# A change to a kernel

A Trainium2 kernel in raw Bass. Each change is traced through the code before it is run; then its result is given, and at the end why.

## The inputs

From the reference program:

~~~python
D_MODEL = 1024
BATCH = 1
SEQ = 512
DEPTH = 1
DEC_BATCH = 1
DEC_SEQ = 32
PAST_LEN = 256
CHUNK = 64
N_META = 16
ROPE_THETA = 500000.0
EPS = 1e-6
QBLOCK = 128
A_HEADS = 8
A_NOPE = 64
A_ROPE = 32
A_V = 64
A_QRANK = 256
A_KVRANK = 128
A_SCALE = (A_NOPE + A_ROPE) ** -0.5
B_HEADS = 8
B_HEAD_DIM = 64
B_ROT = B_HEAD_DIM // 4
B_SCALE = B_HEAD_DIM ** -0.5
IDX_HEADS = 8
IDX_DIM = 64
IDX_ROT = IDX_DIM // 4
IDX_TOPK = 256
IDX_W_SCALE = (IDX_HEADS * IDX_DIM) ** -0.5
PEER_HEADS = 8
PEER_DKEY = 128
N_KEYS = 128
N_EXPERTS = N_KEYS * N_KEYS
PEER_TOPK = 16
PEER_BLOCK = 256
IN_SPLITS = (A_QRANK, A_KVRANK, A_ROPE, B_HEADS * B_HEAD_DIM, B_HEAD_DIM, B_HEAD_DIM,
             IDX_HEADS * IDX_DIM, IDX_HEADS, IDX_DIM, D_MODEL, D_MODEL)
IN_COLS = A_QRANK + A_KVRANK + A_ROPE + B_HEADS * B_HEAD_DIM + 2 * B_HEAD_DIM + IDX_HEADS * IDX_DIM + IDX_HEADS + IDX_DIM + 2 * D_MODEL
kernel_name = 'hybrid_mla_dsa_peer_stream_step'
~~~

The reference program's inputs, by name, type and shape:

~~~text
x_prompt: float32 [1, 512, 1024]
x_sample: float32 [1, 32, 1024]
cache_a_latent: float32 [1, 1, 256, 128]
cache_a_kpe: float32 [1, 1, 256, 32]
cache_b_k: float32 [1, 1, 256, 64]
cache_b_v: float32 [1, 1, 256, 64]
cache_b_idx_k: float32 [1, 1, 256, 64]
meta_tokens: float32 [16, 1024]
ln1_g: float32 [1, 1024]
w_in: float32 [1, 1024, 3688]
a_q_norm_g: float32 [1, 256]
a_kv_norm_g: float32 [1, 128]
a_w_uq: float32 [1, 256, 768]
a_w_ukv: float32 [1, 128, 1024]
a_qk_g: float32 [1, 2, 96]
b_qk_g: float32 [1, 2, 64]
w_o_a: float32 [1, 512, 1024]
w_o_b: float32 [1, 512, 1024]
w_out: float32 [1, 1024, 1024]
ln2_g: float32 [1, 1024]
peer_wq: float32 [1, 1024, 1024]
peer_subkeys: float32 [1, 8, 2, 128, 64]
peer_u: float32 [1, 16384, 1024]
peer_v: float32 [1, 16384, 1024]
~~~

## The kernel

This version passes the check below. Parts that the changes do not touch are left out, as marked.

~~~python
import itertools
import numpy as np
import concourse.bass as bass
from concourse import mybir
F32 = mybir.dt.float32
F32R = mybir.dt.float32r
BF16 = mybir.dt.bfloat16
U32 = mybir.dt.uint32
ALU = mybir.AluOpType
ACT = mybir.ActivationFunctionType
AX_X = mybir.AxisListType.X
P = 128
D = 1024
DC = D // P
SEQ, DEC, META, PAST = 512, 32, 16, 256
TOK = SEQ + DEC + META
NQ = SEQ + DEC
NT = 5
KEYS = META + SEQ + PAST + DEC
KPROMPT = META + SEQ
# ... lines 21 to 25 left out
H = 8
# ... lines 27 to 46 left out
PH = 8
TOPE = 16
SLOTS = PH * TOPE
# ... lines 50 to 66 left out
def rows_of(t):
    return P if t < 4 else DEC + META
def queries_of(t):
    return P if t < 4 else DEC
def key_columns(t):
    if t < 4:
        return [(0, P, META + P * t)]
    if t == 4:
        return [(0, DEC, KSAMPLE), (DEC, META, 0)]
# ... lines 76 to 78 left out
        self.nc, self.at = nc, at
# ... lines 80 to 86 left out
class Chain:
    def __init__(self, eng):
        self.eng, self.n = eng, {}
    def __call__(self, ins, sem):
        ins.then_inc(sem, 1)
        self.n[sem.name] = self.n.get(sem.name, 0) + 1
# ... lines 93 to 102 left out
def project(nc, io, m, sem):
# ... lines 104 to 138 left out
    with psum("ps_x", [P, DC, P]) as ps_x, psum("ps_pj", [P, 2, 512]) as ps_pj, \
# ... lines 140 to 190 left out
        def _(sp):
            sp.dma_start(x2[0][0:DEC, :], io.x_sample[:, :]).then_inc(s_x[0], 16)
            sp.dma_start(x2[0][DEC:DEC + META, :], io.meta_tokens[:, :]).then_inc(s_x[0], 16)
# ... lines 194 to 212 left out
            for n, t in enumerate(FIRST):
                sp.wait_ge(s_norm, n + 1)
                buf = pr[n]
                for dst, c0, w in OUT_COLS:
                    if t < 4:
                        sp.dma_start(io.new_p[dst][META + P * t:META + P * (t + 1), :],
                                     buf[:, c0:c0 + w]).then_inc(s_out[n], 16)
                    else:
                        sp.dma_start(io.new_s[dst][:, :], buf[0:DEC, c0:c0 + w]).then_inc(s_out[n], 16)
                        sp.dma_start(io.new_p[dst][0:META, :],
                                     buf[DEC:DEC + META, c0:c0 + w]).then_inc(s_out[n], 16)
# ... lines 224 to 226 left out
        def _(pool):
            nc.gpsimd.memset(ident[:, :], 0.0).then_inc(s_ident, 1)
            pool.wait_ge(s_ident, 1)
            nc.gpsimd.affine_select(out=ident[:, :], in_=ident[:, :], compare_op=ALU.not_equal, fill=1.0,
                                    base=0, pattern=[[-1, P]], channel_multiplier=1).then_inc(s_ident, 1)
            nc.gpsimd.memset(m.wide_h[:, :, P + DEC + META:], 0.0).then_inc(s_pad, 1)
        @block.scalar
        def _(act):
# ... lines 235 to 243 left out
            def proj_out(t, c):
# ... lines 245 to 248 left out
                else:
                    for a in range(2):
                        ins = nc.scalar.copy(pr[nth[t]][0:DEC + META, PJ * (c + a):PJ * (c + a + 1)],
                                             ps_pj[2 * DEC * a:2 * DEC * a + DEC + META, n % 2, 0:PJ])
                ins.then_inc(s_pr, 1)
            def tr_out(key):
                t, kind, g = key
                n = index[key]
# ... lines 257 to 266 left out
                for r0, nr, k0 in key_columns(t):
                    if kind == "pair" and g == 2:
                        moves.append((m.bik_at(k0, nr), bank[:, 0, r0:r0 + nr]))
                    if kind == "k":
                        moves.append((m.kt_at(k0, nr)[0:AQK, 4 * g:4 * g + 4], bank[0:AQK, :, r0:r0 + nr]))
                nq = queries_of(t)
                if kind == "pair" and g < 2:
                    moves.append((b_of(t)[:, 4 * g:4 * g + 4, 0:nq], bank[:, :, 0:nq]))
                if kind == "q":
                    moves.append((q_of(t)[0:AQK, 4 * g:4 * g + 4, 0:nq], bank[0:AQK, :, 0:nq]))
# ... lines 277 to 473 left out
        def _(pe):
# ... lines 475 to 502 left out
            def turn(key):
                t, kind, g = key
                n = index[key]
# ... lines 506 to 522 left out
            def turns(t, kind):
                for g in range(3 if kind == "pair" else 2):
                    turn((t, kind, g))
# ... lines 526 to 555 left out
            up(5, "kv")
            pe.wait_ge(s_ident, 2)
            x_transposes(4)
            x_transposes(0)
            up(6, "kv")
            projection(0, 0)
            turns(5, "k")
            projection(4, 0)
            turns(6, "k")
            projection(4, 2)
            turn((4, "lat", 0))
            projection(0, 1)
            up(4, "q")
            up(4, "kv")
            turn((0, "lat", 0))
            turns(4, "pair")
            up(0, "q")
            up(0, "kv")
            projection(0, 2)
            turns(4, "q")
            projection(0, 3)
            turns(4, "k")
            turns(0, "q")
            turns(0, "k")
            gate(0)
            turns(0, "pair")
            gate(1)
    m.from_project = {
        "win": [Carried(s, 16) for s in s_win], "proj": Carried(s_proj, len(quarters)), "pr": Carried(s_pr, len(quarters)),
        "mm": Carried(s_mm, len(halves)), "xs": Carried(s_xs, 2), "lat": Carried(s_lat, 2), "norm": Carried(s_norm, 2),
    }
ORDER = (4, 0, 1, 2, 3)
GROUP = 32
GROUPS = P // GROUP
SG = SLOTS // GROUPS
PH2 = PH // GROUPS
BLOCKS = [(i, g) for i, t in enumerate(ORDER) for g in range(GROUPS if t < 4 else 1)]
NB = len(BLOCKS)
NCOL = NB * SG
RING = 9
DRING = 4
KEEP = 32
LAG = 3
LATE = 5
AFTER_TILE = 9
CHOICE_AT = 11
FIRST_AT = (0, TOPE // 2, TOPE)
QD = D // GROUPS
WRING = 4
UNITS = 3 * H
U = 2
PASSES = [(0, 1), (2,), (3,), (4,)]
NP = len(PASSES)
CHUNKS = 3 * DC + DC + PH + 1
PARTS = 11
NSUMS = 3 + NPAIR + 3 * H
S_Q = 3 + H + 1
S_R = S_Q + H
S_K = S_R + H
SETTLE = 4
START = SETTLE + 28
FEW = PAST + DEC
FEW_AT = (0, 3, 8, 15, 27, 34)
CUBE = 0.044715
TANH = float(np.sqrt(2.0 / np.pi))
def first_block(i):
    return BLOCKS.index((i, 0))
def blocks_of(i):
    return [n for n, b in enumerate(BLOCKS) if b[0] == i]
def blocks_through(p):
    return sum(b[0] <= PASSES[p][-1] for b in BLOCKS)
class Ticks:
    def __init__(self, p):
        self.units = UNITS
        self.turn = U * self.units + 6
        self.mix = self.turn + 2
        self.out = self.mix + DC + 1
        self.res = self.out + 4
        self.rows = self.res + 2
        self.ask = self.rows + 2
# ... lines 636 to 688 stand in the diff
STEPS = {}
def ticks_at(b):
    p, k = b // SLOTS + 1, b % SLOTS
    if p >= NP:
        return 0
    if p not in STEPS:
        STEPS[p] = spread_steps(p)
    return STEPS[p][k]
def places(nc, m):
    pl = Plan(nc, m.mid)
    m.buf_q = pl("bufq", [P, H, P])
    m.buf_b = pl("bufb", [P, H, P])
    m.free = pl.at
    m.vm = pl("vm", [P, 2, H * AV])
    m.bias_a = pl("biasA", [P, KPROMPT])
    m.bias_b = pl("biasB", [P, KPROMPT])
    m.buf_h = pl("bufh", [P, DC, P])
    m.oab = pl("oab", [P, 2, H * AV])
    m.qh = pl("qh", [P, PH, P])
    scored_at = pl.at
    m.score = pl("score", [P, KPROMPT])
    m.rel = pl("rel", [P, 2, KPROMPT])
    m.logit = pl("logit", [P, 2, KPROMPT])
    m.prob = pl("prob", [P, 2, KPROMPT])
    m.prob_t = pl("probT", [P, 2, 4, P])
    m.early = pl("early", [P, H, META])
    m.early_t = pl("earlyT", [P, P])
    second = Plan(nc, scored_at)
    m.out_b = [second(f"outb{k}", [P, D]) for k in range(DC // 2)]
    m.qh0 = second("qh0", [P, PH, DEC])
    m.sc0 = second("sc0", [P, 1, PH2, 2, NKEY])
    assert second.at <= pl.at
    m.best = pl("best", [P, 8])
    m.mx = pl("mx", [P, 2, 2])
    m.total = pl("total", [P, 2, H])
    m.inv = pl("inv", [P, H])
    m.sg = pl("sg", [P, 2, DC, P])
    m.part = pl("part", [P, 2, P + DEC])
    m.xb = [pl(f"xb{i}", [P, D]) for i in range(2)]
    m.hrows = [pl(f"hrows{i}", [P, D]) for i in range(2)]
    m.st = pl("st", [P, 2, 4])
    m.px = pl("px", [P, 4])
    m.pst = pl("pst", [P, 3, NSUMS])
    m.inv_n = pl("invn", [P, NSUMS])
    m.wch = [pl(f"wch{i}", [P, D]) for i in range(WRING)]
    m.sc = pl("sc", [P, GROUPS, PH2, 2, NKEY])
    m.work = pl("work", [P, 2 * NKEY])
    m.cand = pl("cand", [P, PH2, TOPE * TOPE])
    m.top = pl("top", [P, PH2, TOPE])
    m.val = pl("val", [P, PH2, 2, TOPE])
    m.ind = pl("ind", [P, PH2, 2, TOPE], U32)
    m.pos = pl("pos", [P, PH2, TOPE], U32)
    m.posb = pl("posb", [P, 2, SG], U32)
    m.posf = pl("posf", [P, 2, SG])
    m.indf = pl("indf", [P, PH2, 2, TOPE])
    m.num = pl("num", [P, TOPE])
    m.pick = pl("pick", [P, 2, SG])
    m.ssum = pl("ssum", [P, 2, PH2])
    m.index = pl("index", [P, 2, SG])
    m.half_w = pl("halfw", [P, 2, SG])
    m.sel = pl("sel", [P, GROUP])
    m.rep = pl("rep", [P, GROUPS, GROUP])
    m.dots = pl("dots", [P, KEEP])
    m.cube = pl("cube", [P, KEEP])
    m.arg = pl("arg", [P, KEEP])
    m.lead = pl("lead", [P, KEEP])
    m.tan = pl("tan", [P, KEEP])
    m.weight = pl("weight", [P, KEEP])
    m.diag = pl("diag", [P, DRING, GROUP])
    m.yo = pl("yo", [P, 2, QD])
    m.rows = [pl(f"rows{i}", [P, 2, D]) for i in range(RING)]
    assert pl.at <= m.end, (pl.at, m.end)
    m.ring = pl.at - RING * 2 * D * 4
    m.late = pl.at - (RING - LATE) * 2 * D * 4
    first = Plan(nc, m.ring)
    m.buf_q0 = first("bufq0", [P, H, DEC])
    m.buf_b0 = first("bufb0", [P, H, DEC])
    m.wide_ot = first("wideot", [P, 2, 4, P + DEC])
    first.at += 6144 + 4 * DC * (P + DEC)
    m.wide_sg = first("widesg", [P, 2, DC, P + DEC])
# ... lines 769 to 772 left out
    first.at = max(first.at, m.late)
# ... lines 774 to 778 left out
def stream(nc, io, m, sem):
# ... lines 780 to 797 left out
    xb, hrows, st, wch, sc, work, cand, top, val = m.xb, m.hrows, m.st, m.wch, m.sc, m.work, m.cand, m.top, m.val
    ind, pos, posb, posf, indf, num, pick, ssum = m.ind, m.pos, m.posb, m.posf, m.indf, m.num, m.pick, m.ssum
    index, half_w, sel, rep, dots, cube, arg, lead = m.index, m.half_w, m.sel, m.rep, m.dots, m.cube, m.arg, m.lead
    tan, weight, diag, yo, rows = m.tan, m.weight, m.diag, m.yo, m.rows
# ... lines 802 to 820 left out
    few_q = m.work[:, :]
# ... lines 822 to 847 left out
    def keys(i):
        return META + P * (tile(i) + 1) if tile(i) < 4 else PAST + DEC
    def chunks(i):
        return [(META + P * j, P, j) for j in range(tile(i) + 1)]
# ... lines 852 to 858 left out
    def wide(i):
        return keys(i) > 512
    def scored(i, u):
        q, nk = queries(i), keys(i)
        if wide(i):
            return ps_f[0:q, 0:2, 0:nk // 2]
        return ps_f[0:q, u % 2, 0:nk]
    def earlies(i, u):
        return 2 * (i - 1) + (u - H) // H
    def shaped(i, buf):
        q, nk = queries(i), keys(i)
        x = buf[0:q, 0:nk]
        return x.rearrange("p (a k) -> p a k", a=2) if wide(i) else x
# ... lines 872 to 899 left out
    K_AT = Q_AT + PH
# ... lines 901 to 904 left out
    loads = [(p, j) for p in range(NP)
             for j in (list(range(J_AT, V_AT + 1)) + list(range(K_AT)) if p
                       else list(range(2 * SOON, O_AT)) + [Q_AT + c for c in ASK_RING])]
# ... lines 908 to 915 left out
    def asked_before(p):
        return 3 + PH * (p - 1)
    def gates_of(p):
        return range(0 if p else SOON, DC)
    def gate_at(p, k):
        n = 6 if p else 9
        j, r = divmod(k, n)
        return (gates_of(p)[j], 0 if r == n // 3 else 1) if 0 <= j < len(gates_of(p)) and r in (n // 3, 2 * n // 3) else None
    def tanh_at(p, k):
        n = 6 if p else 9
        j, r = divmod(k, n)
# ... lines 927 to 930 left out
    with psum("ps_h", [P, D]) as ps_h, psum("ps_v", [P, QD]) as ps_v, \
# ... lines 932 to 1035 left out
        def _(sp):
# ... lines 1037 to 1041 left out
            def load_gate(p, n):
                j, a = divmod(n, 2)
# ... lines 1044 to 1052 left out
            for p, members in enumerate(PASSES):
                if p:
# ... lines 1055 to 1074 left out
                    for dst, c0, w in OUT_COLS:
                        sp.dma_start(io.new_p[dst][META + P * t:META + P * (t + 1), :], pr[:, c0:c0 + w]).then_inc(s_new, 16)
# ... lines 1077 to 1084 left out
                if p:
# ... lines 1086 to 1089 left out
                    for n in range(PH):
# ... lines 1091 to 1113 left out
        def _(pool):
            nc.gpsimd.memset(vm[:, :, :], 0.0).then_inc(s_zero, 1)
            nc.gpsimd.iota(num[:, :], [[1, TOPE]], base=0, channel_multiplier=0,
                           allow_small_or_imprecise_dtypes=True).then_inc(s_num, 1)
            pool.wait_ge(s_zero, 1)
            for h in range(H):
                here, cols = slice(META * h, META * (h + 1)), slice(AV * h, AV * (h + 1))
                pool.dma_start(vm[here, 0, cols], m.va_of(4)[DEC:DEC + META, h, :]).then_inc(s_vm, 16)
                pool.dma_start(vm[here, 1, cols], m.vb_of(4)[DEC:DEC + META, :]).then_inc(s_vm, 16)
            for c in range(NCOL):
# ... lines 1124 to 1133 left out
                pool.indirect_dma_start(rows[c % RING][:, :, :].rearrange("p a d -> p (a d)"), None,
                                        io.peer_uv[:, :], at).then_inc(s_uv[c % RING], 16)
        @block.tensor
        def _(pe):
# ... lines 1138 to 1157 left out
            def row(bank, n, r):
# ... lines 1159 to 1161 left out
            def spread_gains(i):
                pe.wait_ge(s_ht, 2 * (i - 1))
                for n in range(GAINS // P):
                    ins = row(n // 4, n % 4, DC + n)
                ins.then_inc(s_gb, 1)
            def spread_ln2():
                for n in range(DC):
                    ins = row(3 + n // 4, n % 4, n)
# ... lines 1170 to 1206 left out
            def scores(i, u):
                kind, h = unit(u)
                q, nk = queries(i), keys(i)
# ... lines 1210 to 1212 left out
                back = 1 if wide(i) else 2
# ... lines 1214 to 1219 left out
                if kind == "mla":
                    left, right = buf_q[0:AQK, h, 0:q], m.kt_of(0)[0:AQK, h, 0:nk]
                elif kind == "dsa":
                    left, right = buf_b[0:HD, h, 0:q], m.bik_of(0)[0:HD, 0:nk]
                else:
                    left, right = buf_b[HD:P, h, 0:q], m.bik_of(0)[HD:P, 0:nk]
                if wide(i):
                    for a in range(2):
                        ins = nc.tensor.matmul(ps_f[0:q, a, 0:nk // 2], left, right[:, nk // 2 * a:nk // 2 * (a + 1)],
                                               start=True, stop=True)
                else:
                    ins = nc.tensor.matmul(ps_f[0:q, u % 2, 0:nk], left, right, start=True, stop=True)
                ins.then_inc(s_score, 1)
            def turn(i, u):
# ... lines 1234 to 1240 left out
                for j, (c, r, _) in enumerate(chunks(i)):
# ... lines 1242 to 1253 left out
            def values(i, u):
# ... lines 1255 to 1258 left out
                if h == 0:
# ... lines 1260 to 1264 left out
                    nc.tensor.matmul(ps_f[:, 4, :], vm[0:META, 0, AV:AV + P], vm[0:META, 0, :], start=True, stop=False)
                for j, (c, r, row) in enumerate(chunks(i)):
                    ins = nc.tensor.matmul(ps_f[0:q, 4, AV * h:AV * (h + 1)], prob_t[a % 2][0:r, j, 0:q],
                                           value(kind, h, r, row), start=False, stop=False)
# ... lines 1269 to 1302 left out
            def few_values(n):
                pe.wait_ge(s_fptc, n + 1)
                for j, (c, r, row) in enumerate(few_chunks):
                    first, final = j == 0, j == len(few_chunks) - 1
                    if n >= 2:
                        ins = nc.tensor.matmul(few_valued()[:, n, :], few_t[n % 2][0:r, j, :], m.vb_of(row)[0:r, :],
                                               start=first, stop=final)
                        continue
                    for a in range(GROUPS):
                        ins = nc.tensor.matmul(few_valued()[GROUP * a:GROUP * (a + 1), n, :],
                                               few_t[n % 2][0:r, j, GROUP * a:GROUP * (a + 1)],
                                               m.va_of(row)[0:r, GROUPS * n + a, :], start=first, stop=final)
# ... lines 1315 to 1397 left out
            def tile_ask(n):
                if n == 0:
                    pe.wait_ge(s_h2, 4)
                for c in range(DC):
# ... lines 1402 to 1404 left out
                    if n == PH - 1 and c in ASK_RING:
# ... lines 1406 to 1415 left out
            def ask(p, n):
# ... lines 1417 to 1426 left out
            def key_scores(p, i, g, heads=range(PH2)):
# ... lines 1428 to 1435 left out
                w = (keyq if p else key0).rearrange("p (h k) -> p h k", h=PH)
# ... lines 1437 to 1466 left out
            def tile_queries():
# ... lines 1468 to 1474 left out
                for n in range(4, PH):
# ... lines 1476 to 1482 left out
            def front(p):
                at, members = Ticks(p), PASSES[p]
                def due(k, lag, low=0):
                    w = (k - lag) // U
                    u = w % UNITS
                    return (members[-1], u) if k >= lag and (k - lag) % U == 0 and w < at.units and u >= low else None
                for k in range(-at.base, at.all):
                    x, i = k + START - SETTLE, members[0]
# ... lines 1491 to 1513 left out
                    if x := due(k, 3, H):
                        turn(*x)
                    if x := gate_at(p, k):
                        gate(p, *x)
                    if p == 0:
# ... lines 1519 to 1529 left out
                        if k == at.turn - 1:
                            few_turn_out()
                    if k == at.turn:
                        turn_out(members[-1])
                    if at.mix <= k < at.mix + DC:
                        blend(p, k - at.mix)
# ... lines 1536 to 1541 left out
                    if k == at.res:
                        spread_ln2()
                    if k == at.rows:
                        for i in members:
                            turn_rows(i)
                    if at.ask <= k < at.ask + PH:
                        ask(p, k - at.ask)
                    if k == at.key or k == at.key + 1:
                        for i in members:
                            for g in range(len(blocks_of(i))):
                                if (g >= 2) == (k == at.key + 1):
# ... lines 1553 to 1576 left out
            def mix(c):
                n, k = c // SG, c % SG
                pe.wait_ge(s_diag, c + 1)
                for a in range(GROUPS):
                    ins = nc.tensor.matmul(ps_v[GROUP * a:GROUP * (a + 1), :], diag[:, c % DRING, :],
                                           rows[c % RING][:, 1, QD * a:QD * (a + 1)], start=False, stop=(k == SG - 1))
# ... lines 1583 to 1586 left out
            for b in range(NCOL + LAG):
                if b % SLOTS == 0 and b // SLOTS + 1 < NP:
                    ahead = front(b // SLOTS + 1)
                if b >= LAG:
                    if (b - LAG) % SG == 0:
                        residual((b - LAG) // SG)
                    mix(b - LAG)
# ... lines 1594 to 1601 left out
        def _(act):
# ... lines 1603 to 1639 left out
            def pairs_out(p, i):
# ... lines 1641 to 1643 left out
                for g in range(3):
# ... lines 1645 to 1648 left out
                    else:
                        nc.scalar.copy(m.bik_at(META + P * tile(i), P), ps_f[:, 2, 0:P]).then_inc(s_pairc, 1)
            def heads_made(p, i):
                for half in range(2):
                    act.wait_ge(s_key[half], blocks_through(p - 1) + 1)
                for n, bank in enumerate((3, 4, 0, 1)):
                    act.wait_ge(s_qkt, 4 * (i - 2) + n + 1)
                    g = n % 2
                    dst = buf_q[0:AQK, 4 * g:4 * g + 4, :] if n < 2 else m.kt_at(META + P * tile(i), P)[0:AQK, 4 * g:4 * g + 4, :]
                    nc.scalar.copy(dst, ps_f[0:AQK, bank, :].rearrange("p (j k) -> p j k", j=4)).then_inc(s_qkc, 1)
            def relu(i, u):
                q, nk = queries(i), keys(i)
                x = H * (i - 1) + u
                act.wait_ge(s_score, UNITS * (i - 1) + u + 1)
# ... lines 1663 to 1665 left out
            def exponential(i, u):
                kind, h = unit(u)
                q, nk = queries(i), keys(i)
# ... lines 1669 to 1675 left out
                nc.scalar.activation(prob[a % 2][0:q, 0:nk], logit[a % 2][0:q, 0:nk], ACT.Exp,
                                     bias=mx[0:q, a % 2, 1:2], scale=-1.0, accum_out=total[0:q, x, h:h + 1]).then_inc(s_prob, 1)
            def turned_out(i, u):
                a = tile_unit(i, u)
                q = queries(i)
                bl = chunks(i)
# ... lines 1682 to 1688 left out
                nc.scalar.copy(early[:, u % H, :], prob[a % 2][:, 0:META]).then_inc(s_pm, 1)
# ... lines 1690 to 1776 left out
            def front(p):
                at, members = Ticks(p), PASSES[p]
                def due(k, lag, low=0, high=UNITS):
                    w = (k - lag) // U
                    u = w % UNITS
                    here = k >= lag and (k - lag) % U == 0 and w < at.units and low <= u < high
                    return (members[-1], u) if here else None
                for k in range(-at.base, at.all):
                    x, i = k + START - SETTLE, members[0]
# ... lines 1786 to 1812 left out
                    if (x := tanh_at(p, k)) is not None:
                        tanh_gates(p, x)
                    if p == 0:
# ... lines 1816 to 1824 left out
                        if k == at.turn:
                            few_heads_out()
                    if k == at.turn + 1:
# ... lines 1828 to 1833 left out
                    if k == at.res:
                        for i in members:
                            root(i)
                    if k == at.rows + 1:
                        for i in members:
                            columns(p, i)
                    if at.ask + 1 <= k < at.ask + 1 + PH:
                        asked(p, k - at.ask - 1)
                    if k == at.key + 1 or k == at.key + 2:
                        for i in members:
                            for g in range(len(blocks_of(i))):
                                if i and (g >= 2) == (k == at.key + 2):
# ... lines 1846 to 1917 left out
        def _(dve):
# ... lines 1919 to 1931 left out
            def x_columns(p, i):
                if p >= 2:
                    last_w = Q_AT + PH - 1
                    dve.wait_ge(s_wu[slot_of(p - 1, last_w)], uses_of(p - 1, last_w))
                else:
                    dve.wait_ge(s_tile_ask.sem, s_tile_ask.upto(PH))
# ... lines 1938 to 2010 left out
            def index_unit(i, u):
                q, nk = queries(i), keys(i)
# ... lines 2013 to 2015 left out
                if u == 0:
                    step(v.tensor_scalar(score[0:q, 0:nk], rel[x % 2][0:q, 0:nk], w, None, ALU.mult), s_acc)
                else:
                    step(v.scalar_tensor_tensor(out=score[0:q, 0:nk], in0=rel[x % 2][0:q, 0:nk], scalar=w,
                                                in1=score[0:q, 0:nk], op0=ALU.mult, op1=ALU.add), s_acc)
            def hide_ahead(i):
                nk = keys(i)
                if tile(i) < 4:
                    step(v.memset(score[0:CHUNK, nk - CHUNK:nk], NEG), s_step)
            def choose_some(i, h):
                q, nk = queries(i), keys(i)
                kept = score[0:q, 0:nk]
# ... lines 2028 to 2031 left out
            def hide_unchosen(i):
                q, nk = queries(i), keys(i)
                step(v.tensor_scalar(bias_b[0:q, 0:nk], score[0:q, 0:nk], SEEN, HIDE, ALU.is_gt, ALU.mult), s_step)
                if tile(i) < 4:
                    step(v.tensor_tensor(bias_b[0:q, 0:nk], bias_b[0:q, 0:nk], bias_a[0:q, KPROMPT - nk:], ALU.add),
                         s_step)
            def logits(i, u):
                kind, h = unit(u)
                q, nk = queries(i), keys(i)
# ... lines 2041 to 2043 left out
                else:
                    bias = shaped(i, bias_a[:, KPROMPT - nk:] if tile(i) < 4 else bias_a[:, :])
                dve.wait_ge(s_score, UNITS * (i - 1) + u + 1)
# ... lines 2047 to 2136 left out
            def front(p):
                at, members = Ticks(p), PASSES[p]
                def due(k, lag, low=0, high=UNITS):
                    w = (k - lag) // U
                    u = w % UNITS
                    here = k >= lag and (k - lag) % U == 0 and w < at.units and low <= u < high
                    return (members[-1], u) if here else None
                for k in range(-at.base, at.all):
                    x, i = k + START - SETTLE, members[0]
# ... lines 2146 to 2184 left out
                    if (x := due(k, 7)) and x[1] in ((2 * H - 1, UNITS - 1) if p else (UNITS - 1,)):
                        normalise(*x)
                    if p == 0:
# ... lines 2188 to 2194 left out
                        n, r = divmod(k - FEW_AT[1] - 6, 2)
# ... lines 2196 to 2199 left out
                    if at.mix + 1 <= k < at.mix + 1 + DC:
                        merged(p, k - at.mix - 1)
                    if p == 0 and k == at.mix + DC:
                        go_ahead()
                        return
                    if k == at.res:
                        for i in members:
                            residual(p, i)
                    if k == at.res + 1:
# ... lines 2209 to 2250 left out
            def choose(n, part_no):
                i, g = BLOCKS[n]
                if part_no < 4:
# ... lines 2254 to 2256 left out
                    step(top16(val[:, h, a, :], ind[:, h, a, :], sc_of(i)[:, g, h, a, :], work[:, 0:NKEY]),
# ... lines 2258 to 2263 left out
                elif part_no < 7:
                    h = part_no - 5
                    step(top16(top[:, h, :], pos[:, h, :], cand[:, h, :], work[:, :]), s_step)
# ... lines 2267 to 2291 left out
            def first_choose(h):
                here = slice(TOPE * h, TOPE * (h + 1))
                dve.wait_ge(s_sc, h + 1)
                for a in range(2):
                    step((top16 if h else next8)(val[:, h, a, :], ind[:, h, a, :], sc0[:, 0, h, a, :], work[:, 0:NKEY]),
# ... lines 2297 to 2301 left out
                step(top16(top[:, h, :], pos[:, h, :], cand[:, h, :], work[:, :]), s_step)
# ... lines 2303 to 2324 left out
            def dot(c):
# ... lines 2326 to 2329 left out
                u = rows[c % RING][:, 0, :]
# ... lines 2331 to 2412 left out
def rotary_tables():
    pos = np.concatenate([META + np.arange(SEQ), PAST + np.arange(DEC), np.arange(META)]).astype(np.float32)
# ... lines 2415 to 2424 left out
def lay_out(x):
    a = {k: np.asarray(v) for k, v in x.items()}
    rows = lambda w: w.reshape(-1, P, w.shape[-1]).transpose(1, 0, 2)
    w_in = a["w_in"][0]
    cut = np.cumsum([QRANK, KVRANK, ROPE, H * HD, HD, HD, H * HD, H, HD, D])
# ... lines 2430 to 2434 left out
    row = np.zeros((13, P, D), np.float32)
    row[0:12] = whole[:, :, :, 0:3 * 512].reshape(4, 2, P, 3, 512).transpose(3, 0, 2, 1, 4).reshape(12, P, D)
    rest = whole[:, :, :, 3 * 512:].reshape(DC, P, COLS - 3 * 512).transpose(1, 0, 2).reshape(P, -1)
    row[12, :, 0:rest.shape[1]] = rest
    w_o = np.stack([rows(a["w_o_a"][0]), rows(a["w_o_b"][0])])
# ... lines 2440 to 2443 left out
    return {
        "x_prompt": a["x_prompt"][0], "x_sample": a["x_sample"][0], "meta_tokens": a["meta_tokens"],
        "w_tok": np.concatenate([cq, ckv, kpe, pairs, bv, iw], 1).reshape(DC, P, 4, PJ).transpose(2, 1, 0, 3),
        "w_row": row,
# ... lines 2448 to 2452 left out
        "w_uq": rows(a["a_w_uq"][0]), "w_ukv": a["a_w_ukv"][0],
# ... lines 2454 to 2457 left out
        "peer_wq": a["peer_wq"][0].reshape(DC, P, PH, P).transpose(2, 1, 0, 3),
        "ask_rows": a["peer_wq"][0].reshape(DC, P, D),
        "keyb": subkeys.transpose(1, 3, 0, 2).reshape(P, PH * NKEY),
# ... lines 2461 to 2463 left out
_OUTS += [(f"new_{s}_{i}", (n, w)) for s, n in (("p", META + SEQ), ("s", DEC))
# ... lines 2465 to 2486 left out
~~~

## The check

Each version is built for the chip and then run in the instruction-level simulator with its race detector on. The run must end, and the outputs must be finite and agree with the reference within bounds. A version can fail by a data race, a semaphore race, a deadlock, NaN or inf, wrong values, a read of memory that it has not written, or a refusal by the build. The simulator fills memory that was never written with NaN and refuses most reads of bytes that still belong to an earlier tile. The race detector takes semaphore waits and drains, with what follows from them, as order. Queue order serves between TensorE's matmuls and transposes, except in the row-tile case below; on another engine it does not order a compute instruction's write after an earlier compute instruction's read, whatever the distance. It also counts as data races, when nothing orders them, two engines on one PSUM bank and 32-partition quadrant, reads included; two matmuls from different row tiles of one tiling mode into one bank and quadrant; and two Pool instructions in which different Q7 cores both read or both write the same 16 partitions, the cores being counted from each operand's start partition. A wait on an engine's compute instruction covers its earlier compute instructions. Most reads of SBUF or PSUM bytes last written under another tensor's name are refused, padding included.

## Change 1, to the kernel above

~~~diff
--- before.py
+++ after.py
@@ -636,53 +636,11 @@
         self.key = self.ask + PH + 1
         self.all = self.key + 3
         self.base = START if p else 0
-def step_work(p):
-    at, nk, chunks = Ticks(p), META + P * (p + 1), p + 1
-    small, wide = 0.28, 0.89
-    row = 0.16 + nk / 960
-    piece = 2 * (nk / 2400 * 2 + 0.05)
-    pe_head = {5: DC * small, 8: 7 * small, 13: 3 * small, 16: 4 * 0.67 + 2 * wide, 23: 9 * small, 26: 2 * H * small}
-    pe_head.update({x: 4 * wide for x in range(7, 13) if x != 8})
-    pe_head.update({8: 7 * small + 4 * wide, 13: 3 * small + DC * small})
-    dve_head = {2: 1.5, 4: 1.3, 6: 1.4, 10: 1.3, 12: 1.0, 16: 1.8, 18: 2.1, 19: 2.0, 21: 1.9, 22: 3.0, 23: 1.8, 24: 2.0, 25: 1.5}
-    def unit_at(k, lag):
-        w, r = divmod(k - lag, U)
-        return w if r == 0 and 0 <= w < at.units else None
-    work = []
-    for k in range(-at.base, at.all):
-        x = k + START - SETTLE
-        pe, dve = (pe_head.get(x, 0), dve_head.get(x, 1.5 if x < 2 and p > 1 else 0)) if k < 0 else (0, 0)
-        if unit_at(k, 0) is not None:
-            pe += piece
-        if (unit_at(k, 3) or 0) >= H:
-            pe += (chunks + 1) * small
-        if (unit_at(k, 5) or 0) >= H:
-            pe += chunks * small
-        if 0 <= k < 6 * DC and k % 6 in (2, 4):
-            pe += DC * small
-        if (u := unit_at(k, 2)) is not None and u < H:
-            dve += row
-        if (u := unit_at(k, 1)) is not None and u >= H:
-            dve += row + (4 * row if u < 2 * H else 0)
-        if unit_at(k, 7) in (2 * H - 1, UNITS - 1):
-            dve += 0.9
-        if k in (at.turn, at.rows, at.res) or at.mix <= k < at.mix + DC or at.ask <= k < at.ask + PH:
-            pe += DC * small
-        if at.mix + 1 <= k < at.mix + 1 + DC:
-            dve += 0.7
-        if at.out <= k < at.out + 4:
-            pe += 4 * wide
-        if k == at.res:
-            dve += 2.7
-        if k == at.res + 1:
-            dve += 1.5
-        if k in (at.key, at.key + 1):
-            pe += 1.3
-        work.append((pe, dve))
-    return work
 def spread_steps(p):
     first_col, last_col = 0 if p > 1 else AFTER_TILE, SLOTS - 4
-    ends = list(itertools.accumulate(pe + dve + 0.3 for pe, dve in step_work(p)))
+    empty = SETTLE + 2 if p == 1 else 0
+    steps = Ticks(p).all + Ticks(p).base
+    ends = [max(0, n + 1 - empty) for n in range(steps)]
     share = lambda k: (min(max(k, first_col), last_col) - first_col + 0.001) / (last_col - first_col)
     done = [sum(e <= ends[-1] * share(k) for e in ends) for k in range(SLOTS + 1)]
     return [done[k + 1] - done[k] for k in range(SLOTS)]
~~~

### Trace

1. The hunks, in the diff's order.
 - `step_work(p)` is removed. It returned one (pe, dve) cost pair per step of `range(-at.base, at.all)`. It names no buffer, bank or semaphore.
 - `spread_steps(p)` gets `empty = SETTLE + 2 if p == 1 else 0` and `steps = Ticks(p).all + Ticks(p).base`.
 - `ends` was the running sum of `pe + dve + 0.3`. It becomes `max(0, n + 1 - empty)`.
 - `share`, `done` and the returned differences are unchanged. The only product is `STEPS[p][k]`, read by `ticks_at(b)`.
 - No shape, address, operand or semaphore is edited. What changes is how many front steps of pass p are emitted at each column b.

2. Names and build legality. Does anything else need `step_work`? Among the printed lines its one caller is the `ends` line, which is replaced. `itertools` merely becomes unused there. `SETTLE` is 4, `START` is 32, and both stand above the function. `Ticks(p).all` and `.base` exist. No space is taken. This closes.

3. Size of a front. `UNITS = 3 * H` is 24 and `U = 2`, so:
 - `turn = 54`, `mix = 56`, `out = 56 + 8 + 1 = 65`, `res = 69`, `rows = 71`
 - `ask = 73`, `key = 73 + 8 + 1 = 82`, `all = 85`

 For p ≥ 1 `base = 32`, so k runs from -32 to 84, which is 117 steps. `front` on PE and ACT loops over exactly `range(-at.base, at.all)`, and DVE does the same for p ≥ 1.

4. The old count for p = 1. Every step cost at least 0.3, so `ends[0] >= 0.3`. At k = 0, `max(0, 9) - 9 + 0.001` over 115 gives a share of about 0.0000087. Times an end of a few hundred at most, this is far below 0.3. So `done[0] = 0`. From k = 124 on, the share is slightly above 1 and `done[128] = 117`. The differences telescope to `done[128] - done[0] = 117`, so every step was handed out.

5. The new count for p = 1. `empty = 6`, so n = 0 to 5 give `max(0, n - 5) = 0`, n = 6 gives 1, and n = 116 gives 111.
 - k = 0: the threshold is 111 * 0.0000087 = 0.00097. Six entries equal 0 and satisfy `e <= 0.00097`, so `done[0] = 6`.
 - k = 1 to 9: the clamp to `first_col` holds, so `done` stays 6 and `STEPS[1][0..8]` are all 0.
 - k = 10: the threshold is 111 * 1.001 / 115 = 0.966, and `done` is still 6.
 - k = 11: the threshold is 1.93, and `done = 7`.
 - k = 67, the middle: 111 * 58.001 / 115 = 55.98, so `done = 6 + 55 = 61`.
 - k = 124 and later: the threshold is just above 111, and `done = 117`.

 The returned list sums to 117 - 6 = 111. The six counted in `done[0]` belong to no difference.

6. Is `empty` merely harmless, because the first six steps of pass 1 do nothing? The removed model gave x < 2 no head cost for p = 1, and x = k + 28 runs from -4 to 1 over those six. But `ticks_at` supplies only a count, and a front starts at k = -32 whatever the count. Handing out 111 steps therefore performs k = -32 to 78. The steps dropped are the last six, k = 79 to 84, not the six empty ones.

7. Could the remainder be run elsewhere? PE has `if b % SLOTS == 0 and b // SLOTS + 1 < NP: ahead = front(b // SLOTS + 1)`. At b = 128 this rebinds `ahead` to the front of pass 2, with nothing printed that drains the old one. The lines that advance `ahead` by `ticks_at(b)` are left out, so a drain there cannot be excluded. Under the old table none was needed, since the sum was exactly 117.

8. What k = 79 to 84 contain for p = 1, members (2,):
 - PE `ask(p, k - at.ask)` runs for 73 ≤ k < 81, so n = 6 and 7 are lost.
 - PE key scores stand at `k == at.key or k == at.key + 1`, k = 82 and 83. All four blocks of i = 2 are lost.
 - ACT `asked(p, k - at.ask - 1)` runs for 74 ≤ k < 82, so n = 5, 6 and 7 are lost.
 - ACT steps at key + 1 and key + 2, k = 83 and 84, for the same blocks are lost.

 If the generator is off by one at its first yield, the loss moves by one step at most and still takes in the key scores.

9. Who waits on these?
 - DVE `x_columns(2, i)` does `dve.wait_ge(s_wu[slot_of(p - 1, last_w)], uses_of(p - 1, last_w))` with `last_w = Q_AT + PH - 1`. This is the last use of the last query weight of pass 1, which is `ask(1, 7)`. By these names it was never emitted, so its increment never comes.
 - ACT `heads_made(2, 3)` does `act.wait_ge(s_key[half], blocks_through(p - 1) + 1)`. `blocks_through(1)` is 1 + 4 + 4 = 9, so the wait is for 10. The four blocks of i = 2 are missing from the key scores. The increment line itself is left out.
 - DVE `choose(n, part_no)` reads `sc_of(i)[:, g, h, a, :]`. For n = 5 to 8, i = 2, these scores are never produced. `first_choose` shows the pattern `dve.wait_ge(s_sc, h + 1)`; the wait in `choose` is left out.

 DVE feeds the diagonals that PE waits for in `mix` (`pe.wait_ge(s_diag, c + 1)`), and Pool's gathers depend on indices chosen on DVE. Once DVE stops, all streams stop.

10. Might the missing work appear as stale values or a race first? The counters are cumulative, and step 9's wait demands a count that only the omitted instruction can give. Queues are in order per engine: the Trainium skill (ScalarE/VectorE/GpSimdE strict FIFO) puts everything behind a stuck wait behind it as well. Nothing past that wait on DVE can run to give wrong output. No wait before pass 2 is removed except with its own step, so an earlier race is unlikely, though the front steps do move against the columns.

11. Passes 2 and 3. `empty = 0`, so `ends` runs 1 to 117. `done[0]`: 117 * 0.001 / 124 is below 1, so it is 0. `done[128] = 117`, and all steps are emitted. The first columns get one tick at most: k = 1 has threshold 0.94 and `done` 0, k = 2 has 1.89 and `done` 1. The last steps land by column 123. The even spread moves work in time but keeps one table for all engines, so no relative order is seen to break. This place closes apart from what pass 1 left undone.

12. Weighing. The new operands, addresses and names are sound, and passes 2 and 3 get full counts. The deciding fault is arithmetic and independent of schedule: `done[0] = 6` makes pass 1's ticks sum to 111 of 117, cutting off `ask` 6 and 7 and all key scores of that tile. Waits in pass 2 and the choice of block 5 then have no source. The one doubt is an unseen drain of the old front. The forecast is a deadlock.

Verdict before the run: it deadlocks (chance of passing: 9 in 100).

### Result

The version deadlocked.

~~~text
DeadlockException: Deadlock detected!
simulate(): machine quiescent with 48 timeline(s) still parked — deadlock:
  core 0 I-10630: parked on SemWait { wait: SyncWait { sync_type: semaphore, id: 241, ant_name: Some("s_arg"), wait_mode: sem_ge_imm, wait_value: Some(66), wait_reg: None }, receive_overhead_ns: 8 }
  core 0 I-1073: parked on SemWait { wait: SyncWait { sync_type: semaphore, id: 179, ant_name: Some("s_wu2"), wait_mode: sem_ge_imm, wait_value: Some(20), wait_reg: None }, receive_overhead_ns: 0 }
  core 0 I-15294: parked on SemWait { wait: SyncWait { sync_type: semaphore, id: 222, ant_name: Some("s_sc"), wait_mode: sem_ge_imm, wait_value: Some(7), wait_reg: None }, receive_overhead_ns: 7 }
  core 0 I-1891: parked on SemWait { wait: SyncWait { sync_type: semaphore, id: 245, ant_name: Some("s_pv"), wait_mode: sem_ge_imm, wait_value: Some(131), wait_reg: None }, receive_overhead_ns: 8 }
[cut]
~~~

## Trying a fix

Steps 5 and 6 found it: `done[0] = 6` leaves pass 1 six ticks short. `s_sc` parked at 7 and `s_wu2` at 20 likely match step 9's missing scores and step 8's lost `ask` n = 6; the message is cut. Counting from zero through `first_col` restores 117.

~~~diff
--- before.py
+++ after.py
@@ -643,5 +643,5 @@
     ends = [max(0, n + 1 - empty) for n in range(steps)]
     share = lambda k: (min(max(k, first_col), last_col) - first_col + 0.001) / (last_col - first_col)
-    done = [sum(e <= ends[-1] * share(k) for e in ends) for k in range(SLOTS + 1)]
+    done = [sum(e <= ends[-1] * share(k) for e in ends) if k > first_col else 0 for k in range(SLOTS + 1)]
     return [done[k + 1] - done[k] for k in range(SLOTS)]
 STEPS = {}
~~~

For pass 1, `done` is 0 through k = 9 and 6 at k = 10, so column 9 hands out the six free steps and the sum is 117. Passes 2 and 3 keep their counts, as `done[0]` was already 0. The even spread stays. The remaining risk is an order between front steps and columns in left-out lines that the even spread upsets; the key scores still land near column 121, before block 5 is needed. Chance of passing: 85 in 100.

The patched version passed the check.

The pass confirms that pass 1's six missing ticks were the fault, and that the even spread runs once all 117 are handed out; the patched version was not run on a chip. It cures the fault, adds no wait and gives up nothing of the change. The forecast's order of the key scores before block 5 rests partly on left-out lines. By the arithmetic, a floor in the `ends` line would serve as well if it lies above the first threshold, about 0.001 for pass 1.

## Why change 1 failed

Differences of a cumulative count hand out every step only if the count starts at 0. The lines `share` and `done` do not force that: the comparison is `<=` and the threshold at k = 0 is not below 0, so an entry of 0 is counted already there, and would be even without the small offset in `share`. Before the change, the 0.3 added to each entry kept all of them above that threshold.

The missing instructions are absent from the program itself, so by the code a chip would hang too (not run).

The trace in hindsight. The forecast was right, by the true cause. Step 5 decided it with `done[0] = 6` and a sum of 111; step 8 placed the loss in the last six steps. The results settle the doubt of step 7 about an unseen drain of the old front, which rested on left-out lines: waits stayed unmet in the first run, and the patched version, which changes only the count, passed. Steps 8 and 9 fit the parked `s_sc` and `s_wu2` waits, though the message names neither the engine nor the line of either wait.

To carry over. When a table of per-slot step counts is built from differences of a cumulative count, check that the first cumulative value is 0 and that the differences sum to the number of steps, above all where clamped entries can be at or below the first threshold.
